# A change to a kernel

A Trainium2 kernel in Tile. Each change is traced through the code before it is run; then its result is given, and at the end why.

## The inputs

From the reference program:

~~~python
D_MODEL = 1024
BATCH = 1
SEQ = 1024
DEPTH = 2
GRID_W = 64
CTX_LEN = 256
HEAD_DIM = 64
RWKV_HEADS = 6
GQA_Q_HEADS = 6
GQA_KV_HEADS = 2
GQA_REP = GQA_Q_HEADS // GQA_KV_HEADS
NA_HEADS = 4
RWKV_W = RWKV_HEADS * HEAD_DIM
GQA_W = GQA_Q_HEADS * HEAD_DIM
GQA_KV_W = GQA_KV_HEADS * HEAD_DIM
NA_W = NA_HEADS * HEAD_DIM
D_MIX = RWKV_W + GQA_W + NA_W
DECAY_RANK = 32
ICLR_RANK = 32
RWKV_CONV_W = 3 * RWKV_W + 2 * DECAY_RANK + 2 * ICLR_RANK
RWKV_SPLIT = (RWKV_W, 2 * RWKV_W, 3 * RWKV_W, 3 * RWKV_W + 2 * DECAY_RANK)
_SPLIT_SIZES = (RWKV_CONV_W, RWKV_W, GQA_W, GQA_KV_W, GQA_KV_W, GQA_W, NA_W, NA_W, NA_W, NA_W)
D_IN = sum(_SPLIT_SIZES)
SPLIT_POINTS = tuple(int(s) for s in np.cumsum(_SPLIT_SIZES)[:-1])
Q_BLOCK = 128
NA_WIN_ROWS = 8
NA_WIN_COLS = 16
ROPE_THETA = 10000.0
DEEPNORM_ALPHA = (2 * DEPTH) ** 0.25
DEEPNORM_BETA = (8 * DEPTH) ** -0.25
LN_EPS = 1e-5
RMS_EPS = 1e-6
GN_EPS = 64e-5
kernel_name = 'hymba_style_rwkv7_gqa_natten_dit'
def setup_inputs(seed: int = 0) -> dict:
    key = jax.random.key(seed)
    ks = jax.random.split(key, 24)
    def n(k, shape):
        return jax.random.normal(k, shape, jnp.float32)
    inv_d = D_MODEL ** -0.5
    return {
        'x': n(ks[0], (BATCH, SEQ, D_MODEL)),
        'c': n(ks[1], (BATCH, D_MODEL)),
        'ctx': n(ks[2], (BATCH, CTX_LEN, D_MODEL)),
        'c_ctx': n(ks[3], (D_MODEL,)),
        'w_mod': n(ks[4], (DEPTH, D_MODEL, 3 * D_MODEL)) * (0.5 * inv_d),
        'b_mod': 0.01 * n(ks[5], (DEPTH, 3 * D_MODEL)),
        'w_in': n(ks[6], (DEPTH, D_MODEL, D_IN)) * inv_d,
        'w_out': n(ks[7], (DEPTH, D_MIX, D_MODEL)) * (DEEPNORM_BETA * D_MIX ** -0.5),
        'rwkv_conv': jnp.array([0.25, 0.5, 0.25], jnp.float32)[None, :, None]
                     + 0.05 * n(ks[8], (DEPTH, 3, RWKV_CONV_W)),
        'decay_w0': n(ks[9], (DEPTH, 2, RWKV_W)),
        'decay_w2': 0.1 * n(ks[10], (DEPTH, 2, DECAY_RANK, RWKV_W)),
        'iclr_a0': 0.5 * n(ks[11], (DEPTH, 2, RWKV_W)),
        'iclr_a2': 0.1 * n(ks[12], (DEPTH, 2, ICLR_RANK, RWKV_W)),
        'rwkv_k_k': 0.85 + 0.05 * n(ks[13], (DEPTH, RWKV_W)),
        'rwkv_k_a': 1.0 + 0.05 * n(ks[14], (DEPTH, RWKV_W)),
        'rwkv_r_k': 0.1 * n(ks[15], (DEPTH, RWKV_HEADS, HEAD_DIM)),
        'rwkv_gn_g': 1.0 + 0.05 * n(ks[16], (DEPTH, RWKV_W)),
        'rwkv_gn_b': 0.01 * n(ks[17], (DEPTH, RWKV_W)),
        'gqa_q_norm': 1.0 + 0.05 * n(ks[18], (DEPTH, HEAD_DIM)),
        'gqa_k_norm': 1.0 + 0.05 * n(ks[19], (DEPTH, HEAD_DIM)),
        'na_rpb': 0.1 * n(ks[20], (DEPTH, NA_HEADS, 2 * NA_WIN_ROWS - 1, 2 * NA_WIN_COLS - 1)),
        'ln_g': 1.0 + 0.05 * n(ks[21], (DEPTH, D_MODEL)),
        'ln_b': 0.01 * n(ks[22], (DEPTH, D_MODEL)),
    }
def setup_inputs(seed=0):
    import zlib
    import numpy as np
    out = dict(_drawn_inputs(seed))
    spreads = {}
    factors = {'ctx': 8.0,
     'c_ctx': 5.728,
     'b_mod': 8.0,
     'decay_w2': 8.0,
     'iclr_a0': 3.971,
     'iclr_a2': 4.967,
     'rwkv_k_k': 29.394,
     'rwkv_k_a': 8.0,
     'rwkv_r_k': 2.894,
     'rwkv_gn_g': 8.0,
     'rwkv_gn_b': 64.0,
     'gqa_q_norm': 8.0,
     'gqa_k_norm': 8.0,
     'na_rpb': 64.0,
     'ln_b': 3.888}
    for name, (base, spread) in spreads.items():
        noise = np.random.default_rng([zlib.crc32(name.encode()), seed]).standard_normal(out[name].shape)
        drawn = base * np.exp(spread * noise) if base else spread * noise
        out[name] = __import__('jax').numpy.asarray(drawn.astype(out[name].dtype))
    for name, factor in factors.items():
        out[name] = (out[name] * factor).astype(out[name].dtype)
    return out
~~~

## The kernel

This version passes the check below. Parts that the changes do not touch are left out, as marked.

~~~python
from contextlib import ExitStack
import numpy as np
import concourse.bass as bass
import concourse.tile as tile
from concourse import mybir
F32 = mybir.dt.float32
F32R = mybir.dt.float32r
AF = mybir.ActivationFunctionType
ALU = mybir.AluOpType
AX = mybir.AxisListType
PSUM = bass.MemoryType.PSUM
DRAM = bass.MemoryType.DRAM
D = 1024
T = 1280
TC = 256
TL = 1024
DEPTH = 2
NM = 29
KT = 8
# ... lines 20 to 27 left out
M_R, M_K, M_V, M_DA, M_RG = (0, 1, 2), (3, 4, 5), (6, 7, 8), 9, (10, 11, 12)
M_AQ, M_AK, M_AV, M_AG = (13, 14, 15), 16, 17, (18, 19, 20)
M_NQ, M_NK, M_NV, M_NG = (21, 22), (23, 24), (25, 26), (27, 28)
PC_W, PC_KK, PC_KA, PC_RK, PC_GG, PC_GB, PC_A0, PC_QN, PC_KN, PC_LG, PC_LB, NPC = (
    0, 30, 33, 36, 39, 42, 45, 51, 52, 53, 61, 69)
def grouped(t, out=False):
    return t.rearrange("p (g r c) -> p r g c" if out else "p (r g c) -> p r g c", g=8, c=8)
def body(tc, a):
    nc = tc.nc
    st = ExitStack()
    const = st.enter_context(tc.tile_pool(name="const", bufs=1))
    dram = st.enter_context(tc.tile_pool(name="dram", bufs=1, space=DRAM))
    def cload(name, shape, eng):
        t = const.tile(shape, F32, tag="c_" + name, name="c_" + name)
        eng.dma_start(out=t, in_=a[name])
        return t
    silu = cload("c_col", [128, KT, 2], nc.sync)
    ident = cload("ident", [128, 128], nc.gpsimd)
# ... lines 46 to 53 left out
    for i, e in enumerate((64 * RMS_EPS, RMS_EPS, GN_EPS, LN_EPS / ALPHA ** 2)):
        nc.vector.memset(eps[:, i:i + 1], e)
    dp = const.tile([128, DEPTH, 16], F32, tag="dp", name="dp")
    for l in range(DEPTH):
        nc.vector.tensor_scalar(out=dp[:, l, 0:3], in0=pp[:, l, PC_KA:PC_KA + 3], scalar1=0.5, scalar2=None, op0=ALU.mult)
        nc.vector.tensor_scalar(out=dp[:, l, 3:6], in0=pp[:, l, PC_KA:PC_KA + 3], scalar1=-0.5, scalar2=1.0, op0=ALU.mult, op1=ALU.add)
# ... lines 60 to 62 left out
    nc.scalar.activation(out=sg, in_=silu, func=AF.Tanh, scale=0.5)
    nc.vector.tensor_scalar(out=sg, in0=sg, scalar1=0.5, scalar2=0.5, op0=ALU.mult, op1=ALU.add)
# ... lines 65 to 70 left out
    def mod_out(pt, l, g):
        mo = mods[l][:, 8 * g:8 * g + 8, :]
        nc.vector.tensor_tensor(out=mo, in0=pt, in1=bmod[:, l, 8 * g:8 * g + 8].unsqueeze(2).to_broadcast([128, 8, 2]), op=ALU.add)
        if g == 1:
            nc.vector.tensor_scalar(out=mo, in0=mo, scalar1=1.0, scalar2=None, op0=ALU.add)
    def mod_spread(groups, pool, psum):
# ... lines 77 to 83 left out
        for i, (l, g, k) in enumerate(todo):
# ... lines 85 to 90 left out
            else:
                nc.vector.tensor_tensor(out=acc, in0=acc, in1=pm[:, 0:256], op=ALU.add)
            if i + 1 < len(todo):
                nxt = mod_load(pool, *todo[i + 1])
            yield
            if k == KT - 1:
                pt = psum.tile([128, 512], F32, tag="st", name="pt")[:, 0:16].rearrange("p (m j) -> p m j", j=2)
                for m in range(8):
                    q, c = 32 * (m // 2), 128 * (m % 2)
                    nc.tensor.matmul(out=pt[:, m, :], lhsT=acc[:, c:c + 128], rhs=ident[:, q:q + 2], start=True, stop=True)
                mod_out(pt, l, g)
                yield
# ... lines 103 to 110 stand in the diff
    vt_d = dt_("vt_d", [T, 384])
    dd_d = dt_("dd_d", [128, T])
    ls_d = dt_("ls_d", [2, 128, 4, 3, 32])
    inv_d = dt_("inv_d", [2, 128, 2, 12, 32])
    yg_d = dt_("yg_d", [8, 128, T])
    x2_d = dt_("x2_d", [128, KT, T])
    y_d = dt_("y_d", [2, T, 384])
    zs_d = dt_("zs_d", [2, 98, T], F32R)
    def open_h(l):
        s1 = ExitStack()
        hp = s1.enter_context(tc.tile_pool(name=f"h{l}", bufs=1, side="right", reuse_waits="tile"))
        hhi = hp.tile([128, KT, T], F32R, tag="hhi", name="hhi")
        hlo = hp.tile([128, KT, T], F32R, tag="hlo", name="hlo")
        return s1, hhi, hlo
    def make_h(cf, hd, b, x, tmp, eng, ks=range(KT)):
        s1, hhi, hlo = hd
        sl = slice(256 * b, 256 * b + 256)
        for k in ks:
            sc, sh = cf[k]
            nc.scalar.activation(out=hhi[:, k, sl], in_=x[:, k], func=AF.Identity, scale=sc, bias=sh)
            nc.vector.tensor_scalar(out=tmp[:, k], in0=x[:, k], scalar1=sc, scalar2=sh, op0=ALU.mult, op1=ALU.add)
        kr = slice(ks[0], ks[-1] + 1)
        eng.tensor_tensor(out=hlo[:, kr, sl], in0=tmp[:, kr], in1=hhi[:, kr, sl], op=ALU.subtract)
    def load_weights(l, wp, m, bufs):
        nk = KT // 2
        src = a["win"][l, m].rearrange("p (k c) -> p k c", k=KT)
        w = []
        for i in range(2):
            wf = wp.tile([128, nk, 128], F32, tag="wf", name="wf", bufs=2 if bufs > 3 else 1)
            nc.sync.dma_start(out=wf, in_=src[:, nk * i:nk * (i + 1)])
            wh = wp.tile([128, nk, 128], F32R, tag="wh", name="wh", bufs=bufs)
            wl = wp.tile([128, nk, 128], F32R, tag="wl", name="wl", bufs=bufs)
            nc.scalar.copy(wh, wf)
            nc.gpsimd.tensor_tensor(out=wl, in0=wf, in1=wh, op=ALU.subtract)
            w += [(wh[:, k], wl[:, k]) for k in range(nk)]
        return w
    def first_weights(l, later=False):
        sw = ExitStack()
        wp = sw.enter_context(tc.tile_pool(name=f"w{l}", bufs=2, reuse_waits="tile"))
        load = lambda: [load_weights(l, wp, m, 5) for m in (M_DA, M_K[0])]
        if later:
            return sw, wp, load
        with tc.high_priority(offset=200):
            return sw, wp, load()
    def layer_proj(l, hd, fw, lay, mid):
        last = l == DEPTH - 1
        s1, hhi, hlo = hd
        sw, wp, wfirst = fw
        wps = [wp]
        s2 = ExitStack()
        sp = s2.enter_context(tc.tile_pool(name=f"s{l}", bufs=2, reuse_waits="tile"))
        lay.update(lowrank(l, const, s2.enter_context(tc.tile_pool(name=f"aw{l}", bufs=1, reuse_waits="tile"))))
        aw = lay["aw"]
        op_ = s1.enter_context(tc.tile_pool(name=f"o{l}", bufs=2, side="right", reuse_waits="tile"))
        pj = s1.enter_context(tc.tile_pool(name=f"pj{l}", bufs=3, space=PSUM, side="right"))
        sq_ = ExitStack()
        pq = sq_.enter_context(tc.tile_pool(name=f"pq{l}", bufs=4, space=PSUM))
        def load_w(m):
            return load_weights(l, wps[-1], m, 5 if len(wps) == 1 else 3)
        def block(w, b, evac, pool=None):
            t0, n = BLK[b]
            ps = pj.tile([128, 512], F32, tag="pj", name="pj") if pool is None else pool.tile([128, 512], F32, tag="pq", name="pf")
            for k, (wh, wl) in enumerate(w):
# ... lines 174 to 181 left out
        def conv_raw():
            raw = sp.tile([128, 1283], F32, tag="raw", name="raw")
            for c in (0, 257, 1282):
                nc.gpsimd.memset(raw[:, c:c + 1], 0.0)
            def ev(b, ps):
                t0, n = GAP[b]
                nc.scalar.copy(raw[:, 1 + t0:1 + t0 + n], ps)
            return raw, ev
        def conv(m, raw, tag, blocks=(0, 1, 2)):
            o = sp.tile([128, 1281], F32, tag=tag, name=tag)
            c0, c1 = (0, 1281) if 0 in blocks else (257, 1281)
            w = [pp[:, l, PC_W + 10 * i + m:PC_W + 10 * i + m + 1] for i in range(3)]
            nc.vector.tensor_scalar(out=o[:, c0:c1], in0=raw[:, c0 + 1:c1 + 1], scalar1=w[1], scalar2=None, op0=ALU.mult)
            nc.vector.scalar_tensor_tensor(out=o[:, c0:c1], in0=raw[:, c0:c1], scalar=w[0], in1=o[:, c0:c1], op0=ALU.mult, op1=ALU.add)
            nc.vector.scalar_tensor_tensor(out=o[:, c0:c1], in0=raw[:, c0 + 2:c1 + 2], scalar=w[2], in1=o[:, c0:c1], op0=ALU.mult, op1=ALU.add)
            return o
        def conv_proj(m, tag, blocks=(0, 1, 2)):
            raw, ev = conv_raw()
            proj(m, ev, blocks)
            return conv(m, raw, tag, blocks)
        def spill(dst, src, blocks=(0, 1, 2)):
            if 0 in blocks:
                nc.sync.dma_start(out=dst[:, 0:TC], in_=src[:, 0:TC])
            nc.sync.dma_start(out=dst[:, TC:T], in_=src[:, 257:1281])
        blks = (1, 2) if last else (0, 1, 2)
        allb = (0, 1, 2)
        first = [(m, w, conv_raw()) for m, w in zip((M_DA, M_K[0]), wfirst)]
        for b in (1, 2, 0) if l else (0, 1, 2):
            for m, w, (raw, ev) in first:
                block(w, b, ev, None if m == M_DA else pq)
        o9 = conv(M_DA, first[0][2][0], "k")
# ... lines 213 to 215 left out
        for i in range(4):
            stg = sp.tile([128, T], F32, tag=("kkh", "rv")[i % 2], name="stg", bufs=1)
            for j in range(3):
                nc.sync.dma_start(out=stg[32 * j:32 * j + 32, :], in_=dd_d[32 * i:32 * i + 32, :])
            if i < 2:
                d = sp.tile([98, T], F32R, tag="v", name="zstk")
                nc.vector.memset(stg[96:98, :], 1.0)
                nc.scalar.copy(d, stg[0:98, :])
            else:
                d = sp.tile([96, T], F32R, tag=f"astk{i}", name="astk", bufs=1)
                astk.append(d)
                nc.scalar.copy(d, stg[0:96, :])
            nc.vector.tensor_tensor(out=d[64:96, :], in0=stg[64:96, :], in1=d[64:96, :], op=ALU.subtract)
            if i < 2:
                nc.gpsimd.dma_start(out=zs_d[i], in_=d)
        for c in range(3):
            k = conv_proj(M_K[c], "k") if c else conv(M_K[0], first[1][2][0], "k")
            kkh = sp.tile([128, 1281], F32, tag="kkh", name="kkh", bufs=1)
            nc.scalar.activation(out=kkh, in_=k, func=AF.Square, scale=pp[:, l, PC_KK + c:PC_KK + c + 1])
            r = conv_proj(M_R[c], "r", blks)
            spill(rw_d[0, c], r, blks)
            rv = sp.tile([128, 1281], F32, tag="rv", name="rv", bufs=1)
            nc.gpsimd.memset(rv[:, 256:257], 1.0)
            for b in allb:
# ... lines 240 to 247 left out
            nc.scalar.activation(out=kkh, in_=rv, func=AF.Copy, scale=0.5)
            bonus = []
            for b in allb:
                t0, n = GAP[b]
                u0 = BLK[b][0]
                p1 = sp.tile([128, 512], F32, tag="p1", name="p1", bufs=3)
                p2 = sp.tile([128, 512], F32, tag="p2", name="p2")
# ... lines 255 to 257 left out
                for d in range(2):
                    ps = pq.tile([128, 512], F32, tag="pq", name="psa")
                    nc.tensor.matmul(out=ps[:, :n], lhsT=aw[d][0:96, 128 * c:128 * c + 128], rhs=astk[d][:, u0:u0 + n], start=True, stop=True)
                    th = sp.tile([128, 512], F32, tag=f"th{d}", name="th")
                    nc.scalar.activation(out=th[:, :n], in_=ps[:, :n], func=AF.Tanh, scale=0.5, bias=dp[:, l, 6 + 3 * d + c:7 + 3 * d + c])
                    kd = sp.tile([128, 512], F32, tag=f"kd{d}", name="kd")
                    nc.gpsimd.tensor_tensor(out=kd[:, :n], in0=th[:, :n], in1=p2[:, :n], op=ALU.mult)
                    nc.gpsimd.tensor_tensor(out=kd[:, :n], in0=kd[:, :n], in1=p1[:, :n], op=ALU.add)
                    nc.vector.scalar_tensor_tensor(out=th[:, :n], in0=th[:, :n], scalar=1.0, in1=kkh[:, t0:t0 + n], op0=ALU.add, op1=ALU.mult)
                    nc.sync.dma_start(out=rw_d[2 + d, c, :, u0:u0 + n], in_=kd[:, :n])
                    nc.sync.dma_start(out=rw_d[4 + d, c, :, u0:u0 + n], in_=th[:, :n])
                    kds.append(kd)
                if b in blks:
                    nc.gpsimd.tensor_tensor(out=p1[:, :n], in0=kds[0][:, :n], in1=kds[1][:, :n], op=ALU.add)
                    nc.vector.scalar_tensor_tensor(out=p1[:, :n], in0=r[:, t0:t0 + n], scalar=pp[:, l, PC_RK + c:PC_RK + c + 1], in1=p1[:, :n], op0=ALU.mult, op1=ALU.mult)
                    bonus.append((b, p1))
            v = conv_proj(M_V[c], "v")
            for g in range(3):
                tts = range(4 * g, min(4 * g + 4, 10))
                pt = pq.tile([128, 4, 128], F32, tag="pq", name="pt")
                for j, tt in enumerate(tts):
                    c0 = 128 * tt + (1 if tt >= 2 else 0)
                    nc.tensor.transpose(pt[:, j, :], v[:, c0:c0 + 128], ident)
                vt = sp.tile([128, 4, 128], F32, tag="vt", name="vt")
                n = len(tts)
                nc.scalar.copy(vt[:, :n, :], pt[:, :n, :])
                nc.sync.dma_start(out=vt_d[512 * g:512 * g + 128 * n, 128 * c:128 * c + 128].rearrange("(j p) c -> p j c", p=128),
                                  in_=vt[:, :n, :])
            for b, p1 in bonus:
                t0, n = GAP[b]
                u0 = BLK[b][0]
                p2 = sp.tile([128, 512], F32, tag="p2", name="p2")
# ... lines 290 to 293 left out
        s2.close()
        s3 = ExitStack()
        sp = s3.enter_context(tc.tile_pool(name=f"t{l}", bufs=2, reuse_waits="tile"))
        rope = []
        def qk_proj(m, gcol, e, sc, dst, blocks):
            raw = sp.tile([128, T], F32, tag="qr", name="qr")
            sq = sp.tile([128, T], F32, tag="sq", name="sq")
            lo = 0 if 0 in blocks else TC
            def ev(b, ps):
                t0, n = BLK[b]
                nc.scalar.activation(out=sq[:, t0:t0 + n], in_=ps, func=AF.Square)
                nc.scalar.activation(out=raw[:, t0:t0 + n], in_=ps, func=AF.Copy, scale=gcol)
            proj(m, ev, blocks)
            for b in blocks:
# ... lines 308 to 310 left out
                nc.scalar.activation(out=sq[:, t0:t0 + n], in_=ps[:, :n], func=AF.Sqrt, scale=sc, bias=eps[:, e:e + 1])
            nc.vector.reciprocal(sq[:, lo:], sq[:, lo:])
            nc.vector.tensor_tensor(out=raw[:, lo:], in0=raw[:, lo:], in1=sq[:, lo:], op=ALU.mult)
            if not rope:
                for nm in ("cos", "sin"):
                    rope.append(sp.tile([128, TL], F32, tag=nm, name=nm, bufs=1))
                    nc.sync.dma_start(out=rope[-1], in_=a[nm])
            cos, sin = rope
            rot = sp.tile([128, TL], F32, tag="rot", name="rot")
            for q in range(4):
                nc.sync.dma_start(out=rot[32 * q:32 * q + 32, :], in_=raw[32 * (q ^ 1):32 * (q ^ 1) + 32, TC:T])
# ... lines 322 to 328 stand in the diff
                nc.sync.dma_start(out=dst[:, TC:].rearrange("p (g t) -> p g t", g=8)[:, :, 64 * b - 64:64 * b], in_=o.rearrange("p (g t) -> p g t", g=8))
            else:
                nc.sync.dma_start(out=dst[:, t0:t0 + n], in_=o[:, :n])
        def n_proj(m, scale, dst, blocks):
# ... lines 333 to 340 stand in the diff
                t0, n = BLK[b]
                o = op_.tile([128, 512], F32, tag="o", name="o")
                nc.scalar.activation(out=o[:, :n], in_=ps, func=AF.Tanh, scale=0.5)
                nc.vector.scalar_tensor_tensor(out=o[:, :n], in0=o[:, :n], scalar=1.0, in1=ps, op0=ALU.add, op1=ALU.mult)
# ... lines 345 to 353 stand in the diff
        wvl = sp.tile([128, KT, 384], F32R, tag="wvl", name="wvl", bufs=1)
        for g in range(KT):
            wf = wps[-1].tile([128, 384], F32, tag="wf", name="wf", bufs=2)
            nc.sync.dma_start(out=wf, in_=a["wv"][l, :, g])
            nc.scalar.copy(wvh[:, g], wf)
            nc.gpsimd.tensor_tensor(out=wvl[:, g], in0=wf, in1=wvh[:, g], op=ALU.subtract)
        for i in (1, 2):
            qk_proj(M_AQ[i], pp[:, l, PC_QN:PC_QN + 1], 0, 1.0, pair(q_d, i), blks)
        for tt in range(10):
            tsl = slice(128 * tt, 128 * tt + 128)
            ps = pj.tile([128, 384], F32, tag="pj", name="pv")
            for k in range(KT):
                nc.tensor.matmul(out=ps, lhsT=hhi[:, k, tsl], rhs=wvh[:, k], start=(k == 0), stop=False)
                nc.tensor.matmul(out=ps, lhsT=hhi[:, k, tsl], rhs=wvl[:, k], start=False, stop=False)
                nc.tensor.matmul(out=ps, lhsT=hlo[:, k, tsl], rhs=wvh[:, k], start=False, stop=(k == KT - 1))
            o = op_.tile([128, 384], F32, tag="o", name="ov")
            nc.scalar.copy(o, ps)
            nc.sync.dma_start(out=vg_d[tt], in_=o[:, 0:128])
            if tt < 2:
                nc.sync.dma_start(out=vn_d[tt], in_=o[:, 128:384])
# ... lines 374 to 392 stand in the diff
        with ExitStack() as es:
            wq = es.enter_context(tc.tile_pool(name="wm", bufs=3, reuse_waits="tile"))
            xp = es.enter_context(tc.tile_pool(name="xs", bufs=3, reuse_waits="tile"))
            es.enter_context(tc.tile_pool(name="pn", bufs=4, space=PSUM))
            pm = es.enter_context(tc.tile_pool(name="pm", bufs=1, space=PSUM))
            silu32 = xp.tile([128, KT, 32], F32, tag="silu32", name="silu32", bufs=1)
            nc.gpsimd.memset(silu32, 0.0)
            nc.vector.tensor_copy(silu32[:, :, 0:2], silu)
            sel = xp.tile([128, 2], F32, tag="sel", name="sel", bufs=1)
            nc.vector.tensor_reduce(out=sel, in_=ident.rearrange("p (q j) -> p j q", j=32)[:, 0:2, :], op=ALU.add, axis=AX.X)
            mo = mods[0][:, 0:16, :].rearrange("p (g m) j -> p g m j", g=2)
            bm = bmod[:, 0, 0:16].rearrange("p (g m) -> p g m", g=2)
            for m in range(KT):
                wt = wq.tile([128, KT, 256], F32, tag="wt", name="wt")
                nc.sync.dma_start(out=wt, in_=a["wm0"][m])
                x = xp.tile([128, T], F32, tag="x", name="x")
# ... lines 409 to 416 left out
                nc.scalar.copy(rows, ps[:, 0:256])
# ... lines 418 to 420 left out
                nc.vector.tensor_tensor(out=mo[:, :, m], in0=pt, in1=bm[:, :, m].unsqueeze(2).to_broadcast([128, 2, 2]), op=ALU.add)
                nc.vector.tensor_scalar(out=mo[:, 1, m], in0=mo[:, 1, m], scalar1=1.0, scalar2=None, op0=ALU.add)
                tmp = xp.tile([128, T], F32, tag="xm", name="xm", bufs=2)
                s1, hhi, hlo = hd
                for sl, j in ((slice(0, TC), 1), (slice(TC, T), 0)):
                    sc, sh = mo[:, 1, m, j:j + 1], mo[:, 0, m, j:j + 1]
                    nc.scalar.activation(out=hhi[:, m, sl], in_=x[:, sl], func=AF.Identity, scale=sc, bias=sh)
                    nc.vector.tensor_scalar(out=tmp[:, sl], in0=x[:, sl], scalar1=sc, scalar2=sh, op0=ALU.mult, op1=ALU.add)
                (nc.vector, nc.gpsimd)[m % 2].tensor_tensor(out=hlo[:, m], in0=tmp, in1=hhi[:, m], op=ALU.subtract)
        return sw, wp, w
    def lowrank(l, pool, apool):
        zw = [pool.tile([98, 384], F32R, tag=f"zw{d}", name=f"zw{d}") for d in range(2)]
        aw = [apool.tile([96, 384], F32R, tag=f"aw{d}", name=f"aw{d}") for d in range(2)]
        with tc.tile_pool(name=f"lr{l}", bufs=2) as lp:
            for dst, src, w0 in ((zw, "w2", 1), (aw, "a2", 0)):
                for d in range(2):
                    s = lp.tile([98, 384], F32, tag="s", name="s")
                    for j in range(3):
                        nc.sync.dma_start(out=s[32 * j:32 * j + 32, :], in_=a[src][l, d])
                    nc.vector.tensor_copy(dst[d][0:96, :], s[0:96, :])
                    nc.vector.tensor_tensor(out=dst[d][32:64, :], in0=s[32:64, :], in1=dst[d][32:64, :], op=ALU.subtract)
                    if w0:
                        for j in range(2):
                            nc.sync.dma_start(out=s[96 + j:97 + j, :], in_=a["w0"][l, d:d + 1])
                        nc.vector.tensor_copy(dst[d][96:98, :], s[96:98, :])
                        nc.vector.tensor_tensor(out=dst[d][96:98, :], in0=s[96:98, :], in1=dst[d][96:98, :], op=ALU.subtract)
                        nc.vector.tensor_copy(dst[d][96:97, :], s[96:97, :])
        return dict(zw=zw, aw=aw)
    QSA = ((32 * 3, 32 * 1), (32 * 2, 32 * 0))
    QV = ((32 * 2, 32 * 0), (32 * 3, 32 * 1))
    NW = T // 128
    def wave_block(w, d):
# ... lines 453 to 459 stand in the diff
        r2 = es.enter_context(tc.tile_pool(name=f"rx{l}", bufs=1, reuse_waits="tile"))
        r3 = es.enter_context(tc.tile_pool(name=f"ry{l}", bufs=1, reuse_waits="tile"))
        pb = es.enter_context(tc.tile_pool(name=f"pb{l}", bufs=1, space=PSUM))
        pa = es.enter_context(tc.tile_pool(name=f"pa{l}", bufs=2, space=PSUM))
        bank = pb.tile([128, 512], F32, tag="ch", name="ch")
        rs = sa = bank[:, 0:192].rearrange("p (c v) -> p c v", c=3)
        z = bank[:, 0:384].rearrange("p (d c v) -> p d c v", d=2, c=3)
        zw = lay["zw"]
        tri = rp.tile([128, 2, 128], F32, tag="tri", name="tri")
        nc.sync.dma_start(out=tri, in_=a["tri"])
        msk = rp.tile([128, 2, 64], F32, tag="msk", name="msk")
# ... lines 471 to 475 left out
        for g in S:
            for p in range(2):
                o = slice(64 * p, 64 * p + 64)
                nc.vector.tensor_copy(g[o, :, :, p, :], ident[o, 64 * p:64 * p + 64].unsqueeze(1).unsqueeze(1).to_broadcast([64, 4, 3, 64]))
# ... lines 480 to 486 left out
        def wave_pre(w):
            dc = r2.tile([128, 2, 4, 3], F32, tag="dc", name="dc", bufs=4)
            prep[w] = dict(dc=dc, d=[], g=[])
            for d in range(2):
# ... lines 491 to 504 left out
                nc.scalar.activation(out=th, in_=ps, func=AF.Tanh, scale=0.5)
                nc.vector.tensor_scalar(out=th, in0=th, scalar1=1.0, scalar2=None, op0=ALU.add)
# ... lines 507 to 513 left out
                nc.scalar.activation(out=lp[:, :, :, o:o + 32], in_=cu, func=AF.Exp, scale=-0.5 * EM05)
                nc.scalar.activation(out=iv, in_=cu, func=AF.Exp, scale=0.5 * EM05)
                nc.scalar.copy(dc[:, d], lp[:, :, :, 32 * o:32 * o + 1].rearrange("p c j o -> p (j o) c"))
# ... lines 517 to 528 left out
                prep[w]["g"].append(g)
                prep[w]["d"].append((kb, 64 if need_r else 32))
# ... lines 531 to 541 left out
        def wave_gram(w):
            for d in range(2):
                g, kb = prep[w]["g"][d], prep[w]["d"][d][0]
                nr = prep[w]["d"][d][1]
                for h in range(2):
# ... lines 547 to 551 left out
                    for i in range(2):
                        rs_ = slice(64 * i, 64 * i + 64)
                        for p in range(2):
                            nc.vector.tensor_tensor(out=g[64 - 64 * p:128 - 64 * p, 2 * h + i, :, p, :nr], in0=gt[rs_, :, p, :nr],
                                                    in1=msk[rs_, d, :nr].unsqueeze(1).to_broadcast([64, 3, nr]), op=ALU.mult)
# ... lines 557 to 598 left out
        def wave_merge(w):
# ... lines 600 to 602 left out
            for x_, lhs in enumerate((None, po)):
# ... lines 604 to 613 left out
                else:
                    nc.vector.tensor_tensor(out=tt, in0=mg, in1=di[:, 1], op=ALU.subtract)
            prep[w]["tt"] = tt
        def wave_chain(w):
# ... lines 618 to 622 left out
            for j in range(4):
# ... lines 624 to 640 left out
                nc.scalar.copy(rsb, rs)
# ... lines 642 to 650 left out
                for d in range(2):
                    for p in range(2):
                        q = QSA[d][p]
                        eng = nc.scalar.copy if (d, p) != (1, 1) else nc.vector.tensor_copy
                        eng(x[q:q + 32, d, :, p, :], sa[q:q + 32])
# ... lines 656 to 664 left out
                if yst is not None:
                    pend.append(lambda j=j, x=x, jc=jc: out_step(w, j, x, jc, gs, yst))
# ... lines 667 to 669 left out
        def out_step(w, j, x, jc, gs, yst):
# ... lines 671 to 677 left out
            nc.scalar.copy(yst[:, j], y)
# ... lines 679 to 686 left out
        def out_block(b, odd):
# ... lines 688 to 697 left out
            nc.sync.dma_start(out=gt, in_=gate_d[0:3, :, ts_].rearrange("c p t -> p c t"))
            nc.gpsimd.tensor_tensor(out=y, in0=y, in1=yb, op=ALU.add)
            sm = r3.tile([128, 2, 6], F32, tag="sm", name="sm")
            nc.vector.tensor_reduce(out=sm[:, 0], in_=y, op=ALU.add, axis=AX.X)
            nc.vector.tensor_scalar(out=sm[:, 0], in0=sm[:, 0], scalar1=-1.0 / 64, scalar2=None, op0=ALU.mult)
            nc.vector.tensor_tensor(out=y, in0=y, in1=sm[:, 0].unsqueeze(2).to_broadcast([128, 6, 64]), op=ALU.add)
            nc.scalar.activation(out=yb, in_=y, func=AF.Square)
            nc.vector.tensor_reduce(out=sm[:, 1], in_=yb, op=ALU.add, axis=AX.X)
            nc.vector.tensor_scalar(out=sm[:, 1], in0=sm[:, 1], scalar1=1.0 / 64, scalar2=GN_EPS, op0=ALU.mult, op1=ALU.add)
            nc.gpsimd.tensor_tensor(out=sm[:, 1], in0=sm[:, 1], in1=nhalf[:, 0:1].to_broadcast([128, 6]), op=ALU.pow)
            nc.vector.tensor_tensor(out=yb.rearrange("p (c e) v -> p e c v", e=2), in0=y.rearrange("p (e c) v -> p e c v", e=2),
                                    in1=sm[:, 1].rearrange("p (e c) -> p e c", e=2).unsqueeze(3).to_broadcast([128, 2, 3, 64]), op=ALU.mult)
            ps = pa.tile([128, 3, 128], F32, tag="pp", name="pso")
            for c in range(3):
                nc.tensor.transpose(ps[:, c], hv(yb)[:, 128 * c:128 * c + 128], ident)
            for c in range(3):
                nc.scalar.activation(out=y.rearrange("p (c e) v -> p c (e v)", e=2)[:, c], in_=ps[:, c], func=AF.Identity,
                                     scale=pp[:, l, PC_GG + c:PC_GG + c + 1], bias=pp[:, l, PC_GB + c:PC_GB + c + 1])
            ybc = y.rearrange("p (c e) v -> p c (e v)", e=2)
            nc.gpsimd.tensor_tensor(out=ybc, in0=ybc, in1=bv, op=ALU.add)
            nc.vector.tensor_tensor(out=ybc, in0=ybc, in1=gt, op=ALU.mult)
# ... lines 719 to 724 stand in the diff
                v = w + (2 if c in "ikm" else 3)
                if 0 <= v < NW:
                    stages[c](v)
            for i, b in enumerate((11 - w, w) if w > 5 else (0, 1) if w == 1 and not last else ()):
                out_block(b, i)
        for f in pend:
            f()
        es.close()
    def follow(ins, prev):
        tc.add_manual_dep(ins.ins, prev.ins.name, mybir.DependencyInfo(mybir.DependencyClass.NoSync, mybir.DependencyReason.DATA), reason="order")
    def attention(l):
        last = l == DEPTH - 1
        lo = TC if last else 0
        es = ExitStack()
        kw = dict(side="right", reuse_waits="tile")
        ap1 = es.enter_context(tc.tile_pool(name=f"at{l}", bufs=1, **kw))
        ap2 = es.enter_context(tc.tile_pool(name=f"au{l}", bufs=2, **kw))
        pst = es.enter_context(tc.tile_pool(name=f"pst{l}", bufs=2, space=PSUM, side="right"))
        py = es.enter_context(tc.tile_pool(name=f"py{l}", bufs=1, space=PSUM, side="right"))
        wn = es.enter_context(tc.tile_pool(name=f"wn{l}", bufs=1, **kw))
# ... lines 745 to 773 stand in the diff
            nc.sync.dma_start(out=v, in_=src[:, :, col:col + 64].rearrange("j p c -> p j c"))
            return v
        def pair_max(q, k, jobs, nq, bias):
            nm = ap2.tile([128, 8], F32, tag="nm", name="nm")
            for i, job in enumerate(jobs):
                q0 = job["q0"]
                for qt in range(nq // 128):
                    qc = q0 + 128 * qt
                    pcs = job["parts"](qt)
                    mx = ap2.tile([128, 4], F32, tag="mx", name="mx", bufs=4)
                    for n_, (c0, o, bcol) in enumerate(pcs):
                        sp_ = pst.tile([128, 512], F32, tag="sm", name="sm", bufs=2)
                        nc.tensor.matmul(out=sp_[:, :o], lhsT=q[0][:, qc:qc + 128], rhs=k[0][:, c0:c0 + o], start=True, stop=True)
                        if bcol is None:
                            nc.vector.tensor_reduce(out=mx[:, n_:n_ + 1], in_=sp_[:, :o], op=ALU.max, axis=AX.X)
                        else:
                            nc.vector.tensor_tensor_reduce(out=sp_[:, :o], in0=sp_[:, :o], in1=bias[0][:, bcol:bcol + o], scale=1.0, scalar=-3.0e38,
                                                           op0=ALU.add, op1=ALU.max, accum_out=mx[:, n_:n_ + 1])
# ... lines 792 to 794 left out
            for i, job in enumerate(jobs):
                q0 = job["q0"]
                mt = pst.tile([128, 512], F32, tag="sm", name="mt", bufs=2)
                for qt in range(nq // 128):
                    nc.tensor.matmul(out=mt[64:65, 128 * qt:128 * qt + 128], lhsT=nm[:, 4 * i + qt:4 * i + qt + 1], rhs=ident, start=True, stop=True, tile_position=(0, 64))
                nc.scalar.copy(q[1][64:65, q0:q0 + nq], mt[64:65, :nq])
                yield
        def pair_main(q, k, v, jobs, nq, och, bias, end):
            gt = ap2.tile([128, 512], F32, tag="gt", name="gtl")
            ct, cr = divmod(och, 128)
            for i, q0 in enumerate(j["q0"] for j in jobs):
                dst, src = gt[64 * i:64 * i + 64, :nq], gate_d[ct, cr:cr + 64]
                if bias is None:
                    nc.sync.dma_start(out=dst, in_=src[:, q0:q0 + nq])
                else:
                    nc.sync.dma_start(out=dst.rearrange("p (r c) -> p r c", c=32), in_=src[:, TC:].rearrange("p (r c) -> p r c", c=64)[:, :, 32 * i:32 * i + 32])
            y = py.tile([128, 512], F32, tag="y", name="y")
            acc = [ap2.tile([128, 512], F32, tag=f"acc{i}", name=f"acc{i}", bufs=1) for i in range(2)]
            sums = [None, None]
            todo, after = [], []
            def split(c0, c1):
                return [(h, max(c0, 512 * h), min(c1, 512 * h + 512)) for h in range(2) if c0 < 512 * h + 512 and c1 > 512 * h]
            def weigh(stop=False):
                lanes = [[], []]
                for x_ in range(max(len(u[3]) for u in todo)):
                    for i, first, pt, tiles in todo:
                        t, cc, _ = tiles[x_]
                        if cc is None:
                            src = [(i, 0, nq, nq * x_)]
                        else:
                            src = [(h, lo - 512 * h, hi - 512 * h, lo - cc[0]) for h, lo, hi in split(*cc)]
                        for h, c0, c1, p0 in src:
                            for a0 in range(c0, c1, 256):
                                a1 = min(a0 + 256, c1)
                                lanes[h].append((t, pt, a0, a1, p0 + a0 - c0, first and not lanes[h]))
                order = []
                for n_ in range(max(len(z) for z in lanes)):
                    order += [(i, n_) + z[n_] for i, z in enumerate(lanes) if n_ < len(z)]
                for n_, (i, at, t, pt, a0, a1, p0, start) in enumerate(order):
# ... lines 834 to 839 left out
            for g in range(len(jobs[0]["steps"])):
                new = []
                for i, job in enumerate(jobs):
# ... lines 843 to 851 left out
                    pt = ap2.tile([128, 512], F32, tag=f"pt{i}", name=f"pt{i}", bufs=3)
                    eng = nc.vector if i or end else nc.gpsimd
# ... lines 854 to 856 left out
                    else:
                        nc.vector.tensor_tensor(out=pt[:, :w], in0=sp_[:, :w], in1=bias[1][:, b:b + w], op=ALU.add)
# ... lines 859 to 861 left out
                    elif b is None:
                        eng.tensor_tensor(out=acc[i][:, :w], in0=sums[i][:, :w], in1=pt[:, :w], op=ALU.add)
                        sums[i] = acc[i]
                    else:
                        for h, lo, hi in split(*cc):
                            part_ = acc[h][:, lo - 512 * h:hi - 512 * h]
                            eng.tensor_tensor(out=part_, in0=part_, in1=pt[:, lo - cc[0]:hi - cc[0]], op=ALU.add)
                    new.append((i, g == 0, pt, tiles))
                    after.append(mm)
# ... lines 871 to 901 left out
            def spread():
# ... lines 903 to 912 left out
                for i, q0 in enumerate(j["q0"] for j in jobs):
                    dst, src = yg_d[ct, cr:cr + 64], gt[64 * i:64 * i + 64, :nq]
# ... lines 915 to 1002 left out
    def out_weights(l, es, est):
        w1 = es.enter_context(tc.tile_pool(name=f"ow{l}", bufs=1, reuse_waits="tile"))
        w0 = est.enter_context(tc.tile_pool(name=f"of{l}", bufs=4, reuse_waits="tile"))
        wh, wl = [], []
        for m in range(8):
            wf = w0.tile([128, KT, 128], F32, tag="wf", name="wf")
            nc.sync.dma_start(out=wf, in_=a["wout"][l, m].rearrange("p (k c) -> p k c", k=KT))
            wh.append(w1.tile([128, KT, 128], F32R, tag=f"wh{m}", name="wh"))
            wl.append(w1.tile([128, KT, 128], F32R, tag=f"wl{m}", name="wl"))
# ... lines 1012 to 1014 left out
    def out_proj(l, so, ow, x_src, x_dst, hd):
# ... lines 1016 to 1018 left out
        w3 = so.enter_context(tc.tile_pool(name=f"oy{l}", bufs=2, reuse_waits="tile"))
        pj = [so.enter_context(tc.tile_pool(name=f"oj{l}", bufs=3, space=PSUM))]
        n = 256
        NY = 10
        def fetch(b, ys, ks):
            t0 = 256 * b
            for k in ks:
                yf = w3.tile([128, n], F32, tag="yf", name="yf", bufs=2)
                nc.sync.dma_start(out=yf, in_=yg_d[k, :, t0:t0 + n])
                yh = w3.tile([128, n], F32R, tag="yh", name="yh", bufs=NY)
                yl = w3.tile([128, n], F32R, tag="yl", name="yl", bufs=NY)
                nc.scalar.copy(yh, yf)
                nc.gpsimd.tensor_tensor(out=yl, in0=yf, in1=yh, op=ALU.subtract)
                ys.append((yh, yl))
        w2 = es.enter_context(tc.tile_pool(name=f"ox{l}", bufs=2, side="right", reuse_waits="tile"))
# ... lines 1034 to 1037 left out
        pj.append(es.enter_context(tc.tile_pool(name=f"ok{l}", bufs=4, space=PSUM, side="right")))
        pl = es.enter_context(tc.tile_pool(name=f"ol{l}", bufs=1, space=PSUM, side="right"))
# ... lines 1040 to 1057 left out
        def add(b, i, ps, s):
# ... lines 1059 to 1068 left out
        def norm(b, s):
# ... lines 1070 to 1079 left out
            nc.scalar.activation(out=mb, in_=pm[:, 0], func=AF.Copy, scale=-1.0 / D)
            nc.vector.tensor_tensor(out=s, in0=s, in1=mb.unsqueeze(1).to_broadcast([128, KT, n]), op=ALU.add)
# ... lines 1082 to 1085 left out
            nc.scalar.activation(out=mb, in_=pm[:, 1], func=AF.Sqrt, scale=1.0 / D, bias=eps[:, 3:4])
            nc.vector.reciprocal(mb, mb)
            for h_ in range(2):
                ks = slice(4 * h_, 4 * h_ + 4)
                nc.vector.tensor_tensor(out=s[:, ks], in0=s[:, ks], in1=mb.unsqueeze(1).to_broadcast([128, 4, n]), op=ALU.mult)
            if not last:
                j = 1 if b == 0 else 0
                make_h([(gb[:, 0, k, j:j + 1], gb[:, 1, k, j:j + 1]) for k in range(KT)], hd, b, s, sq, nc.vector)
            for m in range(8):
                nc.gpsimd.tensor_scalar(out=s[:, m], in0=s[:, m], scalar1=pp[:, l, PC_LG + m:PC_LG + m + 1], scalar2=pp[:, l, PC_LB + m:PC_LB + m + 1], op0=ALU.mult, op1=ALU.add)
# ... lines 1096 to 1098 left out
        def norm_last(b, s):
# ... lines 1100 to 1109 left out
            nc.scalar.activation(out=mb, in_=pm[:, 0], func=AF.Copy, scale=-1.0 / D)
            parts = [range(k, k + 2) for k in range(0, KT, 2)]
            for ks in parts:
                v = s[:, ks[0]:ks[-1] + 1]
                nc.vector.tensor_tensor(out=v, in0=v, in1=mb.unsqueeze(1).to_broadcast([128, 2, n]), op=ALU.add)
# ... lines 1115 to 1117 left out
            nc.scalar.activation(out=mb, in_=pm[:, 1], func=AF.Sqrt, scale=1.0 / D, bias=eps[:, 3:4])
# ... lines 1119 to 1121 left out
            for ks in parts:
                kr = slice(ks[0], ks[-1] + 1)
                nc.vector.tensor_tensor(out=s[:, kr], in0=s[:, kr], in1=mb.unsqueeze(1).to_broadcast([128, 2, n]), op=ALU.mult)
                if not last:
                    make_h([(gb[:, 0, k, j:j + 1], gb[:, 1, k, j:j + 1]) for k in range(KT)], hd, b, s, sq, nc.vector, ks)
                for m in ks:
                    g_, b_ = pp[:, l, PC_LG + m:PC_LG + m + 1], pp[:, l, PC_LB + m:PC_LB + m + 1]
                    if last and m % 2 == 0:
                        nc.scalar.activation(out=s[:, m], in_=s[:, m], func=AF.Identity, scale=g_, bias=b_)
                    else:
                        nc.gpsimd.tensor_scalar(out=s[:, m], in0=s[:, m], scalar1=g_, scalar2=b_, op0=ALU.mult, op1=ALU.add)
# ... lines 1133 to 1138 left out
        for x_, b in enumerate(order):
# ... lines 1140 to 1143 left out
            for k, ps in enumerate(half(0, ys)):
                if k == 3:
                    next(nm, None)
            add(b, 0, ps, s)
            if nxt is not None:
                fetch(nxt, yn, kord[0:NY - KT])
            for k, ps in enumerate(half(1, ys)):
# ... lines 1151 to 1155 left out
                elif k == 3 and nxt is not None:
                    fetch(nxt, yn, kord[NY - KT:NY - KT + 2])
                elif k == 5 and nxt is not None:
                    fetch(nxt, yn, kord[NY - KT + 2:NY - KT + 4])
                elif k == 7 and nxt is not None:
                    fetch(nxt, yn, kord[NY - KT + 4:KT])
            add(b, 1, ps, s)
# ... lines 1163 to 1166 left out
        so.close()
        fw = None if last else first_weights(l + 1)
        for _ in nm:
            pass
        es.close()
        return fw
    hd = open_h(0)
    fw = h_first(hd)
    with tc.tile_pool(name="zt", bufs=1) as ztp:
        zt = ztp.tile([128, 384], F32, tag="zt", name="zt")
        nc.gpsimd.memset(zt, 0.0)
        for i in range(4):
# ... lines 1179 to 1185 stand in the diff
            ow = out_weights(l, so, es)
        hd = None if l == DEPTH - 1 else open_h(l + 1)
        fw = out_proj(l, so, ow, a["xT"] if l == 0 else x2_d, x2_d if l == 0 else a["out"], hd)
    st.close()
def arrays(inp):
    f = np.ascontiguousarray
    x, ctx = np.asarray(inp["x"])[0], np.asarray(inp["ctx"])[0]
    o = {}
    xa = np.concatenate([ctx, x], 0).T
    o["xT"] = f(xa.reshape(KT, 128, T).transpose(1, 0, 2))
    cc = np.stack([np.asarray(inp["c"])[0], np.asarray(inp["c_ctx"])], 1)
# ... lines 1197 to 1210 left out
    ang = np.concatenate([ar, ac, ar, ac], -1).T
# ... lines 1212 to 1219 left out
    dup = lambda z: np.concatenate([np.asarray(z)] * 2, -1)
    o["pp"] = f(np.concatenate(
        [cols(cv[:, i]) for i in range(3)]
        + [cols(inp[n]) for n in ("rwkv_k_k", "rwkv_k_a", "rwkv_r_k", "rwkv_gn_g", "rwkv_gn_b", "iclr_a0")]
        + [cols(dup(np.asarray(inp[n])[:, perm[:64]])) for n in ("gqa_q_norm", "gqa_k_norm")] + [ cols(inp["ln_g"]), cols(inp["ln_b"])], -1))
    o["ident"] = np.eye(128, dtype=np.float32)
# ... lines 1226 to 1230 left out
    fw = np.concatenate([ii < t, ii <= t], 1)
    bw = np.concatenate([ii > t, ii >= t], 1)
    o["msk"] = f(np.stack([np.tile(fw, (4, 1)), np.tile(bw, (4, 1))], 1).astype(np.float32))
# ... lines 1234 to 1243 left out
    def table(q0, nq, k0, nk, q_first):
# ... lines 1245 to 1248 left out
        return pad[:, :, ix if q_first else ix.T]
# ... lines 1250 to 1253 left out
def kernel(**inputs):
# ... lines 1255 to 1264 left out
    return np.ascontiguousarray(o.transpose(1, 0, 2).reshape(D, TL).T)[None]
~~~

## The check

Each version is built for the chip and then run in the instruction-level simulator with its race detector on. The run must end, and the outputs must be finite and agree with the reference within bounds. A version can fail by a data race, a semaphore race, a deadlock, NaN or inf, wrong values, a read of memory that it has not written, or a refusal by the build. The simulator fills memory that was never written with NaN and refuses most reads of bytes that still belong to an earlier tile. Tile gives a tile its slot at its first write; tiles of one tag take their slots in the order in which the code first writes them, while other ready work may be reordered; a deadlock over slots is found when the kernel is built.

## Change 1, to the kernel above

~~~diff
--- before.py
+++ after.py
@@ -103,8 +103,8 @@
     def dt_(name, shape, dt=F32):
         return dram.tile(shape, dt, tag=name, name=name)
     gate_d = dt_("gate_d", [8, 128, T])
-    q_d = dt_("q_d", [10, 64, T])
-    k_d = dt_("k_d", [6, 64, T])
+    q_d = dt_("q_d", [2, 10, 64, T])
+    k_d = dt_("k_d", [2, 6, 64, T])
     vg_d = dt_("vg_d", [10, 128, 128])
     vn_d = dt_("vn_d", [10, 128, 256])
     rw_d = dt_("rw_d", [7, 3, 128, T])
@@ -322,7 +322,12 @@
             nc.gpsimd.tensor_tensor(out=rot, in0=rot, in1=sin, op=ALU.mult)
             nc.gpsimd.tensor_tensor(out=raw[:, TC:], in0=raw[:, TC:], in1=cos, op=ALU.mult)
             nc.vector.tensor_tensor(out=raw[:, TC:], in0=raw[:, TC:], in1=rot, op=ALU.add)
-            nc.sync.dma_start(out=dst[:, lo:], in_=raw[:, lo:])
+            hi = sp.tile([128, T], F32R, tag="hi", name="hi")
+            lw = sp.tile([128, T], F32R, tag="lw", name="lw")
+            nc.scalar.copy(hi[:, lo:], raw[:, lo:])
+            nc.gpsimd.tensor_tensor(out=lw[:, lo:], in0=raw[:, lo:], in1=hi[:, lo:], op=ALU.subtract)
+            for d, z in zip(dst, (hi, lw)):
+                nc.sync.dma_start(out=d[:, lo:], in_=z.bitcast(F32)[:, lo:])
         def store(dst, b, o):
             t0, n = BLK[b]
             if b:
@@ -333,8 +338,14 @@
             def ev(b, ps):
                 t0, n = BLK[b]
                 o = op_.tile([128, 512], F32, tag="o", name="o")
-                nc.scalar.activation(out=grouped(o, True) if b else o[:, :n], in_=grouped(ps) if b else ps, func=AF.Copy, scale=scale)
-                store(dst, b, o)
+                hi = sp.tile([128, 512], F32R, tag="hi", name="hi")
+                lw = sp.tile([128, 512], F32R, tag="lw", name="lw")
+                view = (lambda z: grouped(z, True)) if b else (lambda z: z[:, :n])
+                nc.scalar.activation(out=view(o), in_=grouped(ps) if b else ps, func=AF.Copy, scale=scale)
+                nc.scalar.copy(hi[:, :n], o[:, :n])
+                nc.gpsimd.tensor_tensor(out=lw[:, :n], in0=o[:, :n], in1=hi[:, :n], op=ALU.subtract)
+                for d, z in zip(dst, (hi, lw)):
+                    store(d, b, z.bitcast(F32))
             proj(m, ev, blocks)
         def g_proj(m, dst, blocks):
             def ev(b, ps):
@@ -345,9 +356,7 @@
                 nc.sync.dma_start(out=dst[:, t0:t0 + n], in_=o[:, :n])
             proj(m, ev, blocks)
         def pair(dst, i):
-            return dst[2 * i:2 * i + 2].rearrange("h d t -> (h d) t")
-        for i, m in list(enumerate(M_RG))[:2]:
-            g_proj(m, gate_d[i], blks)
+            return [dst[j, 2 * i:2 * i + 2].rearrange("h d t -> (h d) t") for j in range(2)]
         qk_proj(M_AK, pp[:, l, PC_KN:PC_KN + 1], 1, 1.0 / 64, pair(k_d, 0), allb)
         qk_proj(M_AQ[0], pp[:, l, PC_QN:PC_QN + 1], 0, 1.0, pair(q_d, 0), blks)
         wvh = sp.tile([128, KT, 384], F32R, tag="wvh", name="wvh", bufs=1)
@@ -374,19 +383,20 @@
             else:
                 for j in range(2):
                     nc.sync.dma_start(out=vn_d[2:10].rearrange("g (r c) v -> r g c v", c=8)[2 * tt - 4 + j], in_=o[64 * j:64 * j + 64, 128:384])
-        for i, m in list(enumerate(M_RG))[2:]:
-            g_proj(m, gate_d[i], blks)
-        s3.close()
-        sw.close()
-        sq_.close()
-        mid()
-        wps.append(s1.enter_context(tc.tile_pool(name=f"v{l}", bufs=2, side="right", reuse_waits="tile")))
         for i, m in enumerate(M_NK):
             n_proj(m, 1.0, pair(k_d, 1 + i), allb)
         for i, m in enumerate(M_NQ):
             n_proj(m, 0.125, pair(q_d, 3 + i), blks)
-        for i, m in list(enumerate(M_AG + M_NG))[::-1]:
-            g_proj(m, gate_d[3 + i], blks)
+        s3.close()
+        sw.close()
+        sq_.close()
+        def gates(first):
+            if first:
+                wps.append(s1.enter_context(tc.tile_pool(name=f"v{l}", bufs=2, side="right", reuse_waits="tile")))
+            for i, m in enumerate(M_RG) if first else list(enumerate(M_AG + M_NG))[::-1]:
+                g_proj(m, gate_d[i if first else 3 + i], blks)
+        mid(gates)
+        gates(False)
         s1.close()
     def h_first(hd):
         sw, wp, load = first_weights(0, later=True)
@@ -453,7 +463,7 @@
         if d == 0:
             return w
         return 1 - w if w < 2 else 11 - w
-    def rwkv(l, lay):
+    def rwkv(l, lay, gates):
         last = l == DEPTH - 1
         es = ExitStack()
         rp = es.enter_context(tc.tile_pool(name=f"rw{l}", bufs=1, reuse_waits="tile"))
@@ -719,6 +729,8 @@
             nc.sync.dma_start(out=yg_d[0:3, :, ts_].rearrange("c p t -> p c t"), in_=ybc)
         stages = dict(p=wave_pre, g=wave_gram, l=wave_low, i=wave_inv, k=wave_kt, m=wave_merge)
         for w in range(-3, NW):
+            if w == -1:
+                gates(True)
             if w >= 0:
                 wave_chain(w)
             for c in "ikpglm":
@@ -745,29 +757,25 @@
         ms = mod_spread(((1, 2),) if last else ((0, 2), (1, 1), (1, 0)), wn, pst)
         onec = ap1.tile([128, 32], F32, tag="onec", name="onec")
         nc.vector.memset(onec, 1.0)
-        nl = [0]
-        def dup(src, c0=0):
+        k2s = [ap1.tile([65, T], F32R, tag=f"k2{i}", name=f"k2{i}") for i in range(2)]
+        for z in k2s:
+            nc.vector.tensor_scalar(out=z[64:65, :], in0=ident[64:65, 0:64].unsqueeze(2).to_broadcast([1, 64, 20]), scalar1=0.0, scalar2=1.0, op0=ALU.mult, op1=ALU.add)
+        nl = [0, 0]
+        def fetch(dsts, c0=0):
             nl[0] += 1
-            sg_ = ap2.tile([128, T], F32, tag="k1", name="stg") if nl[0] == 2 else ap2.tile([128, T], F32, tag="stg", name="stg", bufs=1)
             eng = nc.scalar if nl[0] <= 2 else nc.sync
-            for i in range(2):
-                eng.dma_start(out=sg_[64 * i:64 * i + 64, c0:], in_=src[:, c0:])
-            return sg_
+            for d, src in dsts:
+                eng.dma_start(out=d.bitcast(F32)[:, c0:], in_=src[:, c0:])
         def load_k(h):
-            sg_ = dup(k_d[h])
             k1 = ap2.tile([128, T], F32R, tag="k1", name="k1")
-            k2 = ap2.tile([65, T], F32R, tag="k2", name="k2")
-            nc.scalar.copy(k1, sg_)
-            nc.gpsimd.tensor_tensor(out=k2[0:64, :], in0=sg_[0:64, :], in1=k1[0:64, :], op=ALU.subtract)
-            nc.vector.tensor_scalar(out=k2[64:65, :], in0=sg_[64:65, :], scalar1=0.0, scalar2=1.0, op0=ALU.mult, op1=ALU.add)
+            k2 = k2s[nl[1] % 2]
+            nl[1] += 1
+            fetch([(k1[0:64], k_d[0, h]), (k1[64:128], k_d[0, h]), (k2[0:64], k_d[1, h])])
             return k1, k2
         def load_q(h):
-            sg_ = dup(q_d[h], lo)
             q1 = ap2.tile([128, T], F32R, tag="q1", name="q1")
             q2 = ap2.tile([65, T], F32R, tag="q2", name="q2")
-            nc.scalar.copy(q1[:, lo:], sg_[:, lo:])
-            nc.scalar.copy(q2[0:64, lo:], q1[0:64, lo:])
-            nc.gpsimd.tensor_tensor(out=q1[64:128, lo:], in0=sg_[64:128, lo:], in1=q1[64:128, lo:], op=ALU.subtract)
+            fetch([(q1[0:64], q_d[0, h]), (q1[64:128], q_d[1, h]), (q2[0:64], q_d[0, h])], lo)
             return q1, q2
         def load_v(src, col):
             v = ap2.tile([128, 10, 64], F32, tag="v", name="v")
@@ -1179,7 +1187,7 @@
             nc.gpsimd.dma_start(out=inv_d[i // 2, :, i % 2].rearrange("p c t -> p (c t)"), in_=zt)
     for l in range(DEPTH):
         lay = {}
-        layer_proj(l, hd, fw, lay, lambda: rwkv(l, lay))
+        layer_proj(l, hd, fw, lay, lambda gates: rwkv(l, lay, gates))
         attention(l)
         so = ExitStack()
         with ExitStack() as es:
~~~

### Trace

1. The hunks in order:
 - `q_d` and `k_d` gain a leading axis of 2.
 - `qk_proj` adds tiles `hi` and `lw`, F32R, in pool `t{l}`, and stores two planes.
 - `n_proj` adds `hi` and `lw` under the same tags and stores two planes.
 - `pair` returns a list of two views. The first two `M_RG` projections leave their place.
 - The third `M_RG` projection moves too, and `n_proj` moves before `s3.close()`. Pool `v{l}` is opened inside `gates(True)`.
 - `rwkv` takes `gates` and calls `gates(True)` at `w == -1`.
 - `attention` gets persistent `k2s` in `ap1`. Row 64 is written once, and planes arrive by DMA through `bitcast(F32)`. The staging tag `stg` goes.
 - The lambda passes `gates` on.

2. DRAM shapes. `dst[j, 2 * i:2 * i + 2]` of `[2, 10, 64, T]` is `[2, 64, T]`, flattened to `[128, T]`. `pair(q_d, 0..2)` fills heads 0 to 5, and `pair(q_d, 3..4)` fills 6 to 9. `k_d` takes 0,1 from `M_AK` and 2 to 5 from `M_NK`. All ten and six heads have a writer in both planes. `load_q` and `load_k` read `[0, h]` and `[1, h]`, the planes written as `hi` and `lw`.

3. Values. Formerly `k1` was the rounded copy and `k2` was staging minus `k1`. Now `hi` is `nc.scalar.copy` of `raw`, `lw` is `raw - hi`, both written F32R, and the bytes move unchanged. `q1[0:64]` is hi, `q1[64:128]` lo and `q2[0:64]` hi, as before. The arithmetic matches.

4. Does the DMA cast? The Trainium skill's DMA page says a cast is SWDGE-only and a float32r destination always casts. These DMAs run on `nc.sync` and `nc.scalar`, with `d.bitcast(F32)` as destination or `z.bitcast(F32)` as source, so both sides are F32. No cast arises. Whether the builder objects to a float32r matmul operand filled through an F32 view, the Trainium skill does not say; this stays a residual risk.

5. `n_proj` blocks. For b=0, n=256: `view(o)` is `o[:, :256]`, `hi[:, :256]` is written, and `store` sends `o[:, :n]`. For b=1, `grouped(o, True)` fills all 512 columns, then `hi[:, :512]` is copied and stored to group columns 0:64. For b=2 the columns are 64:128. All read columns are written. The permutation is applied once, in `o`. `nc.gpsimd` reads only `o` and `hi`, both SBUF, so PSUM is not touched by it.

6. Last layer. `blks` is (1, 2), `lo` is 256. `qk_proj` writes `hi[:, 256:]` and stores the same range; `fetch(..., lo)` loads the same. For K, `allb` gives 0:1280. `q2` row 64 is still written by `nc.scalar.copy(q[1][64:65, ...])`. No unwritten columns are visible here.

7. Space in `t{l}`, bytes per partition: `qr` and `sq` 10240 each, `rot` 8192, `cos` and `sin` 8192 together, `wvh` and `wvl` 24576, `hi` and `lw` 20480. The sum is 81920. `hhi` and `hlo` take 2·8·1280·4 = 81920, `o` 4096, and pool `w{l}` 4096 + 10240 + 10240 = 24576. The total is 192512. Printed constants (`ident` 512, `pp` 552, `zw` 3072, `mods`, `dp`) add about 5 KiB. The usable amount is about 212992, so some 14 KiB remain.

8. Space in `rwkv`. Pool `v{l}` used to open after `rwkv` closed its pools. Now it coexists: `wf` 2048, `wh` and `wl` 3·2048 each, 14336 in all, beside 81920 + 4096 already held on the right. About 105 KiB stay for `rw`, `rx` and `ry`. Their tiles lie mostly on left-out lines, so the total cannot be formed. Printed ones are modest (`dc` 4·96, `tri` 1024, `msk` 512). This is an open point.

9. Pool nesting. `v{l}` is on the right, on top of `o{l}`; the `rwkv` SBUF pools are on the left. `es.close()` closes only the left ones, and `s1.close()` later closes `v{l}`, `pj`, `o{l}`, `h{l}` in reverse order. Attention opens its right pools afterwards. The order is kept.

10. PSUM. `pj` (3 banks) was already open through `mid()`, beside `pb` and `pa`. `sq_` is closed before `mid`, and `g_proj` already ran in that state for `M_AG`. Nothing grows. Gate tiles live in `pj` and the chain lives in `bank`, in distinct banks, so no collision arises.

11. Gate data. `out_block` reads `gate_d[0:3]`; its first call is at w=1 in layer 0, and at w=6 (blocks 5, 6) in layer 1. `gates(True)` is written at w=-1, the third trip. For the last layer, blocks 2 to 9 cover columns 256:1280, which blks (1, 2) wrote. `gates(False)` writes `gate_d[3:8]` before attention reads them. Tile orders the DRAM accesses.

12. Weights. `gates(True)` appends `v{l}` before `g_proj`, so `wps[-1]` is open, not the closed `w{l}`. `len(wps)` is 2, giving bufs 3. `gates(False)` does not append again. `n_proj` runs while `sw` and `s3` are open, and `g_proj` uses `op_`, not `sp`.

13. Persistent `k2s`. Rows 0:64 are refilled every second `load_k`; row 64 keeps its ones. Does a refill overtake readers? The dependency on the same tile makes the DMA wait for matmuls already traced. Could load h+2 be traced before the readers of h? The former `k2` tag had 2 slots and `k1` still has; that no more than two heads' loads are in use at once is likely, but the loop that traces the loads is on left-out lines. Rotation is therefore likely sound.

14. Row 64 initialisation. `in0=ident[64:65, 0:64].unsqueeze(2).to_broadcast([1, 64, 20])` has 1280 elements, and the output `z[64:65, :]` has 1280 in two dimensions. The values are 0·0 + 1 = 1. The dimension counts differ while the counts of elements agree; the Trainium skill does not say that the builder demands equal shapes. SBUF input and output both begin at partition 64.

15. Slots. `hi` and `lw` have two slots each; every tile is written, read by its DMA and released, without a later tile needed first. In attention, removing `stg` frees 5120 bytes, and the two `k2` tiles equal the two former slots.

16. Weighing. No race, wrong value or unwritten read follows from the printed lines. The riskiest new access is the refill of `k2s[nl[1] % 2]`, likely safe by the order of the loads and same-tile dependencies. What remains is a possible build refusal: room beside `rwkv`, the float32r view, or the shape in step 14. None is shown to occur, so a pass is forecast.

Verdict before the run: it passes the check (chance of passing: 70 in 100).

### Result

The version passed the check. It also gave the right result on a Trainium2 chip.

## Why change 1 passed

A near version produced NaN or inf:

~~~text
NonfiniteError: gate_d_92 has 49152 nan elements, 100%
~~~

From that version to this one:

~~~diff
--- before.py
+++ after.py
@@ -391,8 +391,11 @@
         sw.close()
         sq_.close()
-        mid()
-        wps.append(s1.enter_context(tc.tile_pool(name=f"v{l}", bufs=2, side="right", reuse_waits="tile")))
-        for i, m in list(enumerate(M_RG + M_AG + M_NG))[::-1]:
-            g_proj(m, gate_d[i], blks)
+        def gates(first):
+            if first:
+                wps.append(s1.enter_context(tc.tile_pool(name=f"v{l}", bufs=2, side="right", reuse_waits="tile")))
+            for i, m in enumerate(M_RG) if first else list(enumerate(M_AG + M_NG))[::-1]:
+                g_proj(m, gate_d[i if first else 3 + i], blks)
+        mid(gates)
+        gates(False)
         s1.close()
     def h_first(hd):
@@ -461,5 +464,5 @@
             return w
         return 1 - w if w < 2 else 11 - w
-    def rwkv(l, lay):
+    def rwkv(l, lay, gates):
         last = l == DEPTH - 1
         es = ExitStack()
@@ -727,4 +730,6 @@
         stages = dict(p=wave_pre, g=wave_gram, l=wave_low, i=wave_inv, k=wave_kt, m=wave_merge)
         for w in range(-3, NW):
+            if w == -1:
+                gates(True)
             if w >= 0:
                 wave_chain(w)
@@ -1183,5 +1188,5 @@
     for l in range(DEPTH):
         lay = {}
-        layer_proj(l, hd, fw, lay, lambda: rwkv(l, lay))
+        layer_proj(l, hd, fw, lay, lambda gates: rwkv(l, lay, gates))
         attention(l)
         so = ExitStack()
~~~

The riskiest point is the reset-free hand-over of `gate_d[0:3]`. `out_block` loads `gate_d[0:3, :, ts_]` inside `rwkv`, so the three `M_RG` projections must be written in program order before the first such load. Change 1 removes them from their old place ahead of `mid()`.

The line that keeps this right is `if w == -1: gates(True)`. It traces `g_proj` for `M_RG` on the third trip of `range(-3, NW)`. The first `out_block` calls come at w=1 in layer 0 and at w=6 in layer 1. Tile then has a write on which each load can depend.

The near version called `mid()` first and ran `M_RG + M_AG + M_NG` afterwards. Its message, "gate_d_92 has 49152 nan elements, 100%", fits one load exactly: 3 × 128 × 128 = 49152. That is likely the layer 0 load for block 0 or 1. In layer 1 the same order would have read layer 0's gates (not run).

The deciding rule comes from the code and the stated check: dependencies follow the order in which the code writes the accesses, and the simulator fills never-written memory with NaN. The chip has no such fill; there the near version would multiply by leftover bytes (not run).

The trace in hindsight. Step 11 decided it: it finds the reader, the first calls at w=1 and w=6, and the write at w=-1. Step 12 adds that `v{l}` is open by then.

Step 10 is false in "g_proj already ran in that state for M_AG": those projections ran after `mid()` had returned and `rwkv` had closed `pb` and `pa`. Its conclusion stands, since `pj` was open throughout and `g_proj` opens no pool.

Step 8 left the room beside `rwkv` open on left-out lines, and step 13 inferred the load order from the old two-slot tag. The pass settles the room, the float32r view of step 4 and the differing shapes of step 14 for this kernel. The chip run gave the right result too.

To carry over. When a producer of a DRAM buffer is moved into or past a callback, find the callback's first load of that buffer in each layer and check that the write is traced before it.
